# A change to a kernel

A Trainium2 kernel in raw Bass. Each change is traced through the code before it is run; then its result is given, and at the end why.

## The inputs

From the reference program:

~~~python
D_MODEL = 1024
BATCH = 1
SEQ = 512
DEPTH = 2
N_META = 16
HG_HEADS = 8
HG_KDIM = 128
HG_VDIM = 128
HG_WIDTH = HG_HEADS * HG_VDIM
HG_QK_WIDTH = HG_HEADS * HG_KDIM
CHUNK = 16
AT_HEADS = 8
AT_HEAD_DIM = 64
AT_WIDTH = AT_HEADS * 2 * AT_HEAD_DIM
MIX_WIDTH = HG_WIDTH + AT_WIDTH
Q_BLOCK = 128
ROPE_THETA = 10000.0
NORM_EPS = 1e-6
F_FLOOR = 1e-30
IN_COLS = (HG_QK_WIDTH, HG_QK_WIDTH, HG_QK_WIDTH, HG_WIDTH, HG_WIDTH,
           AT_WIDTH, AT_WIDTH, AT_WIDTH, AT_WIDTH)
IN_WIDTH = 9216
kernel_name = "hymba_hgrn2_diffattn_encoder"
_drawn_inputs = setup_inputs
def setup_inputs(seed: int = 0) -> dict:
    key = jax.random.key(seed)
    ks = jax.random.split(key, 10)
    f32 = jnp.float32
    return {
        "x": jax.random.normal(ks[0], (BATCH, SEQ, D_MODEL), f32),
        "meta_tokens": jax.random.normal(ks[1], (N_META, D_MODEL), f32),
        "norm_g": 1.0 + 0.02 * jax.random.normal(ks[2], (DEPTH, D_MODEL), f32),
        "w_in": jax.random.normal(ks[3], (DEPTH, D_MODEL, IN_WIDTH), f32) * D_MODEL ** -0.5,
        "hg_lb_logits": jax.random.normal(ks[4], (DEPTH, 2, HG_QK_WIDTH), f32),
        "hg_norm_g": 1.0 + 0.02 * jax.random.normal(ks[5], (DEPTH, HG_VDIM), f32),
        "diff_lambda": 0.1 * jax.random.normal(ks[6], (DEPTH, 4, AT_HEAD_DIM), f32),
        "diff_subln_g": 1.0 + 0.02 * jax.random.normal(ks[7], (DEPTH, 2 * AT_HEAD_DIM), f32),
        "w_out": jax.random.normal(ks[8], (DEPTH, MIX_WIDTH, D_MODEL), f32) * MIX_WIDTH ** -0.5,
        "final_norm_g": 1.0 + 0.02 * jax.random.normal(ks[9], (D_MODEL,), f32),
    }
def setup_inputs(seed=0):
    import zlib
    import numpy as np
    out = dict(_drawn_inputs(seed))
    spreads = {}
    factors = {'hg_norm_g': 4.737, 'diff_subln_g': 6.23, 'final_norm_g': 2.855}
    for name, (base, spread) in spreads.items():
        noise = np.random.default_rng([zlib.crc32(name.encode()), seed]).standard_normal(out[name].shape)
        drawn = base * np.exp(spread * noise) if base else spread * noise
        out[name] = jnp.asarray(drawn.astype(out[name].dtype))
    for name, factor in factors.items():
        out[name] = (out[name] * factor).astype(out[name].dtype)
    return out
~~~

## The kernel

This version passes the check below. Parts that the changes do not touch are left out, as marked.

~~~python
import math
from contextlib import ExitStack
import concourse.bass as bass
import numpy as np
from concourse import mybir
P = 128
DEPTH = 2
D_MODEL = 1024
N_META = 16
SEQ = 512
T = N_META + SEQ
HALF = T // 2
HG_HEADS = 8
AT_HEADS = 8
AT_HEAD_DIM = 64
HEADS = HG_HEADS + AT_HEADS
KT = D_MODEL // P
IN_TILES = 9216 // P
OUT_TILES = D_MODEL // P
NORM_EPS = 1e-6
F_FLOOR = 1e-30
ROPE_THETA = 10000.0
N_CHUNKS = SEQ // P
LEVELS = 8
META_LEVELS = 5
HG_TILES = ("zf", "zb", "q", "v", "g")
AT_TILES = ("aq", "ak", "av", "ag")
# ... lines 28 to 30 left out
for _m in (2, 4, 8, 16, 32, 64, 128):
    TOTALS_AT[_m] = _at
    _at += T // _m
TOTALS = _at
# ... lines 35 to 66 stand in the diff
    f32 = mybir.dt.float32
# ... lines 68 to 75 left out
    with ctx:
        def sb(name, shape, dt=f32):
            return ctx.enter_context(nc.sbuf_tensor(name, shape, dt))
        def sem(name):
            return ctx.enter_context(nc.semaphore(name))
# ... lines 81 to 83 left out
        mix_hi = sb("mix_hi", [P, 8, T], f32r)
        mix_lo = sb("mix_lo", [P, 8, T], f32r)
# ... lines 86 to 89 left out
        ident = sb("ident", [P, P])
        ones = sb("ones", [P, P])
# ... lines 92 to 102 left out
        lam = sb("lam", [P, DEPTH])
        stage = sb("stage", [P, 2, 2, T])
        gate_f = sb("gate_f", [P, 3, T])
        totals = sb("totals", [P, 3, TOTALS])
        decay = sb("decay", [P, 4, T])
        qkk = sb("qkk", [P, 2, 3, T])
        qk_dec = sb("qk_dec", [P, 2, 2, T])
        gates = sb("gates", [P, 2, T])
        v_t = sb("v_t", [P, T])
        v_main = sb("v_main", [P, N_CHUNKS, P])
        v_meta = sb("v_meta", [N_META, P])
        cols = sb("cols", [P, 2 * N_CHUNKS + 2, P])
        state_f = sb("state_f", [P, N_CHUNKS, P])
# ... lines 116 to 124 stand in the diff
        proj = [ctx.enter_context(nc.psum_tensor(f"proj{i}", [P, 2, 512], f32)) for i in range(2)]
        pair = ctx.enter_context(nc.psum_tensor("pair", [P, 2, 512], f32))
        main = ctx.enter_context(nc.psum_tensor("main", [P, 512], f32))
        meta = ctx.enter_context(nc.psum_tensor("meta", [P, 512], f32))
# ... lines 129 to 132 left out
        ones_set = sem("ones_set")
        hi_cut = sem("hi_cut")
        lo_cut = sem("lo_cut")
        unit_done = sem("unit_done")
        evacuated = [sem(f"evacuated{i}") for i in range(2)]
        stage_read = sem("stage_read")
        decay_set = sem("decay_set")
        qk_ready = sem("qk_ready")
        level_done = sem("level_done")
# ... lines 142 to 144 left out
        v_ready = sem("v_ready")
        k_turned = sem("k_turned")
        k_ready = sem("k_ready")
        kv_done = sem("kv_done")
# ... lines 149 to 155 stand in the diff
        mix_lo_ready = sem("mix_lo_ready")
# ... lines 157 to 159 left out
        p_ready = sem("p_ready")
# ... lines 161 to 163 left out
        pv_read = sem("pv_read")
# ... lines 165 to 172 left out
        act_step = sem("act_step")
        dve_step = sem("dve_step")
        halves = (slice(0, HALF), slice(HALF, T))
        both = slice(0, HALF)
        def chunk(c):
            return slice(N_META + c * P, N_META + (c + 1) * P)
        def evac_count(t):
            return t // 2 + 1
        def two(ap):
            return ap.rearrange("p (h n) -> p h n", h=2)
# ... lines 183 to 214 left out
            sp.wait_ge(out_stored, 16 * KT)
# ... lines 216 to 223 stand in the diff
                                   w_hi[:, u % N_CUT, :, :].bitcast(f32), ALU.subtract)\
# ... lines 225 to 241 stand in the diff
            for l in range(DEPTH):
                base = l * LAYER_UNITS
                def follow(units):
                    for i in units:
                        if base + i + N_CUT < DEPTH * LAYER_UNITS:
                            cut_low(base + i + N_CUT)
# ... lines 248 to 259 stand in the diff
            own = [0]
            def step(ins):
                own[0] += 1
                ins.then_inc(act_step, 1)
                return own[0]
            def cut_high(u):
                act.wait_ge(raw_in[u % N_RAW], 16 * (u // N_RAW + 1))
                if u >= N_CUT:
                    act.wait_ge(unit_done, u - N_CUT + 1)
                act.activation(w_hi[:, u % N_CUT, :, :], w_raw[:, u % N_RAW, :, :], ACT.Copy)\
                    .then_inc(hi_cut, 1)
            def square_h(n, k):
                if n == 0:
                    act.wait_ge(x_in, 16 * (KT + 1))
                else:
                    t = (n - 1) * LAYER_UNITS + OUT_B + k
                    act.wait_ge(evacuated[t % 2], evac_count(t))
# ... lines 277 to 288 stand in the diff
                    act.wait_ge(u_ready, l * KT + k + 1)
# ... lines 290 to 296 stand in the diff
                    act.wait_ge(unit_done, t + 1)
                else:
                    act.wait_ge(unit_done, t + 1)
                    use = (l * HEADS + c) * 3 + STAGE_USE.get(what, 0)
                    if what not in ("q", "v", "av") and use >= 2:
                        act.wait_ge(stage_read, use - 1)
                    a, b = two(stage[:, use % 2, 0, :]), two(stage[:, use % 2, 1, :])
                    done = evacuated[t % 2]
                    if what in ("zf", "zb"):
                        step(act.activation(a, src, ACT.Sigmoid))
                        act.activation(b, src, ACT.Sigmoid, scale=-1.0).then_inc(done, 1)
                    elif what == "q":
                        act.activation(two(qkk[:, c % 2, 0, :]), src, ACT.Copy).then_inc(done, 1)
                    elif what in ("v", "av"):
                        act.activation(two(v_t[:, :]), src, ACT.Copy).then_inc(done, 1)
                    elif what in ("g", "ag"):
# ... lines 313 to 316 left out
                        act.activation(b, src, ACT.Copy).then_inc(done, 1)
# ... lines 318 to 323 left out
            def copy_v(n):
                act.wait_ge(v_turned, n + 1)
                step(act.activation(v_main[:, :, :], main[:, :].rearrange("p (c n) -> p c n", c=4), ACT.Copy))
                act.activation(v_meta[:, :], meta[0:N_META, 0:P], ACT.Copy).then_inc(v_ready, 1)
            def hgrn(l, c, s):
# ... lines 329 to 335 stand in the diff
                    act.wait_ge(k_turned, 2 * g + 2)
                    step(act.activation(cols[:, 4:7, :],
# ... lines 338 to 351 stand in the diff
                if s == 0:
                    copy_v(n)
                if i < 5:
                    rows = P if i < 4 else N_META
                    if comp == 0 and i >= 2:
                        act.wait_ge(p_ready, a * 5 + i - 1)
                    act.wait_ge(max_ready, a * 10 + 2 * i + comp + 1)
                    act.activation(two(decay[0:rows, 2 * (i % 2) + comp, :]), pair[0:rows, :, both],
                                   ACT.Exp, bias=neg_max[0:rows, i % 2, comp:comp + 1],
# ... lines 361 to 372 stand in the diff
                    act.wait_ge(p_turned, a * 5 + j + 1)
                    step(act.activation(cols[:, 0:4, 0:rows],
                                        main[:, :].rearrange("p (c n) -> p c n", c=4)[:, :, 0:rows],
# ... lines 376 to 393 stand in the diff
                square_h(0, k)
            for u in range(N_RAW, N_CUT):
                cut_high(u)
            for l in range(DEPTH):
                cut_u(l)
                if l == 0:
                    act.wait_ge(lb_max, 1)
                    act.activation(lb_work[:, 0:2, :], lb_work[:, 0:2, :], ACT.Exp).then_inc(lb_exp, 1)
                    act.wait_ge(lb_max, 2)
# ... lines 403 to 416 stand in the diff
            cut_u(DEPTH)
        @block.vector
        def _(dve):
            own = [0]
            def step(ins):
                own[0] += 1
                ins.then_inc(dve_step, 1)
                return own[0]
            def after(w):
                dve.wait_ge(dve_step, w)
            def prepare_lower_bounds():
# ... lines 428 to 453 left out
                for l in range(DEPTH):
                    init = 0.8 - 0.6 * math.exp(-0.3 * l)
# ... lines 456 to 462 stand in the diff
                w = step(dve.tensor_scalar(g_final[:, :], g_final[:, :], math.sqrt(D_MODEL), None, ALU.mult))
                after(w)
            def inverse_rms(roots):
# ... lines 466 to 472 stand in the diff
                            dve.wait_ge(u_lo_ready, l * KT + k - 4 + 1)
                        dve.scalar_tensor_tensor(qk_dec[:, (k % 4) // 2, k % 2, :], h[:, k, :],
                                                 g_in[:, l, k:k + 1], sq[:, :], ALU.mult, ALU.mult)\
                            .then_inc(u_ready, 1)
                    if k > 0:
                        j = k - 1
                        dve.wait_ge(u_hi_ready, l * KT + j + 1)
                        dve.tensor_tensor(u_lo[:, j, :], qk_dec[:, (j % 4) // 2, j % 2, :],
# ... lines 481 to 492 stand in the diff
                    dve.wait_ge(unit_done, t + 1)
                    dve.tensor_tensor(two(h[:, j, :]), two(h[:, j, :]), proj[t % 2][:, :, both], ALU.add)\
# ... lines 495 to 500 left out
                if use:
                    dve.wait_ge(stage_read, use)
# ... lines 503 to 528 left out
            def copy_level(g, lv):
                dve.wait_ge(level_done, g * LEVELS + lv + 1)
                src = pair[:, lv % 2, :].rearrange("p (c n) -> p c n", c=N_CHUNKS)
                if lv == 0:
                    dve.tensor_copy(score[:, :, :], src).then_inc(level_read, 1)
                else:
                    dve.wait_ge(level_read, g * LEVELS + lv)
                    mask = masks[:, lv, :].unsqueeze(1).to_broadcast([P, N_CHUNKS, P])
                    dve.copy_predicated(score[:, :, :], mask, src).then_inc(level_read, 1)
            def copy_meta_levels(g):
                dve.wait_ge(level_done, g * LEVELS + META_LEVELS)
                w = step(dve.tensor_copy(score_meta[:, :], meta[0:N_META, 0:N_META]))
                for lv in range(1, META_LEVELS):
# ... lines 542 to 546 left out
                    else:
                        ins.then_inc(meta_read, 1)
            last_decay = {}
            def level_products(g, c, lv):
# ... lines 551 to 557 stand in the diff
                step(dve.tensor_tensor(block_half(dst, m, 1), block_half(qkk_c[:, 0:3:2, :], m, 1),
                                       block_half(decay[:, 0:2, :], m, 1), ALU.mult))
                if lv >= 2:
                    after(last_decay["first"])
                dve.tensor_tensor(block_half(dst, m, 0), block_half(qkk_c[:, 0:2, :], m, 0),
                                  block_half(decay[:, 2:4, :], m, 0), ALU.mult).then_inc(qk_ready, 1)
                if lv >= 2:
                    after(last_decay["totals"])
                first = 0 if m < N_META else N_META
                n_pairs = (T - first) // (2 * m)
                out_at = TOTALS_AT[2 * m]
                last_decay["totals"] = step(dve.tensor_tensor(
                    totals[:, :, out_at:out_at + n_pairs],
                    block_totals(slice(0, 3), m, 0), block_totals(slice(0, 3), m, 1), ALU.mult))
                def spread(a, half):
                    t = block_totals(a, m, half)
                    return t.unsqueeze(3).to_broadcast([P, 2, n_pairs, m])
                second = block_half(decay[:, 0:2, :], m, 1)
                last_decay["second"] = step(dve.tensor_tensor(second, second, spread(slice(0, 2), 0), ALU.mult))
                firsts = block_half(decay[:, 2:4, :], m, 0)
                last_decay["first"] = step(dve.tensor_tensor(firsts, firsts, spread(slice(1, 3), 1), ALU.mult))
            def chain_states(g):
# ... lines 580 to 584 left out
                for j in range(3):
# ... lines 586 to 591 left out
                    ins = dve.scalar_tensor_tensor(state_f[:, j + 1, :], state_f[:, j, :],
                                                   totals[:, 0, at + j:at + j + 1],
                                                   pair[:, 1, (j + 1) * P:(j + 2) * P], ALU.mult, ALU.add)
                    if j < 2:
# ... lines 596 to 629 stand in the diff
                dve.wait_ge(s_done, a * 10 + 2 * i + comp + 1)
                dve.tensor_reduce(neg_max[0:rows, i % 2, comp:comp + 1], pair[0:rows, :, both],
                                  axis=mybir.AxisListType.XY, op=ALU.max, negate=True)\
                    .then_inc(max_ready, 1)
            def attend(l, c, s):
                a = l * AT_HEADS + c - HG_HEADS
# ... lines 636 to 657 stand in the diff
                    dve.wait_ge(x_in, 16 * (KT + 1))
# ... lines 659 to 667 left out
                for c in range(HEADS):
                    for s in range(steps_of(c)):
                        (hgrn if c < HG_HEADS else attend)(l, c, s)
                        for i in units_after(c, s):
# ... lines 672 to 685 stand in the diff
                    if t >= 2:
# ... lines 687 to 694 stand in the diff
                wh, wl = w_hi[:, t % N_CUT, k, :], w_lo[:, t % N_CUT, k, :]
                for w, x, p in ((wh, hi, 0), (wh, lo, 1), (wl, hi, 2)):
                    for n, cols_n in enumerate(halves):
                        ins = pe.matmul(proj[t % 2][:, n, both], w, x[:, k, cols_n],
                                        start=(k == 0 and p == 0), stop=(k == KT - 1 and p == 2))
                if k == KT - 1:
# ... lines 701 to 711 stand in the diff
                                    start=(k == 0), stop=(k == KT - 1))
                ins.then_inc(h_sq_summed, 1)
            def turn_v(l, c):
                if l == 0 and c == 0:
# ... lines 716 to 721 stand in the diff
            def level(g, c, lv):
                pe.wait_ge(qk_ready, g * 10 + lv + 1)
                if lv >= 2:
                    pe.wait_ge(level_read, g * LEVELS + lv - 1)
                q = qkk[:, c % 2, 0, :] if lv == 0 else qk_dec[:, lv % 2, 0, :]
                k = qk_dec[:, lv % 2, 1, :]
                if lv < META_LEVELS:
                    pe.matmul(meta[0:N_META, lv * N_META:(lv + 1) * N_META], k[:, 0:N_META],
                              q[:, 0:N_META], start=True, stop=True)
                for j in range(N_CHUNKS):
# ... lines 732 to 753 stand in the diff
                        ins = pe.transpose(pair[:, 0, j * P:(j + 1) * P], qk_dec[:, 0, 1, chunk(j)],
                                           ident[:, :])
                    ins.then_inc(k_turned, 1)
                    pe.wait_ge(qk_ready, g * 10 + 10)
                    pe.wait_ge(level_read, g * LEVELS + 8)
                    pe.wait_ge(meta_read, g + 1)
                    for j in range(N_CHUNKS - 1):
# ... lines 761 to 767 stand in the diff
                                        start=True, stop=True)
                    ins.then_inc(kv_done, 1)
                    pe.wait_ge(k_ready, 2 * g + 2)
                    pe.matmul(pair[:, 1, 0:P], cols[0:N_META, 7, :], v_meta[:, :], start=True, stop=True)
                    for j in range(N_CHUNKS - 1):
# ... lines 773 to 801 stand in the diff
                    part = slice(comp * AT_HEAD_DIM, (comp + 1) * AT_HEAD_DIM)
                    if s > 0:
                        pe.wait_ge(exp_done, a * 10 + s)
                    for b, keys in enumerate(halves):
                        ins = pe.matmul(pair[0:rows, b, both], qkk[part, c % 2, 0, cs],
                                        qkk[part, c % 2, 1, keys], start=True, stop=True)
                    ins.then_inc(s_done, 1)
                if comp == 0 and 2 <= i < 7:
                    j = i - 2
# ... lines 811 to 835 stand in the diff
                for i in range(len(HG_TILES)):
                    for k in range(KT):
                        piece(l, i, k)
                for c in range(HEADS):
# ... lines 840 to 847 stand in the diff
                sum_squares(l + 1, OUT_TILES - 1)
def packed_weights(w_in, w_out):
    units = np.empty((DEPTH * LAYER_UNITS, P, KT, P), w_in.dtype)
# ... lines 851 to 857 stand in the diff
# ... lines 858 to 866 left out
    level = np.zeros((P, P), np.int64)
# ... lines 868 to 870 left out
    inv = np.float32(ROPE_THETA) ** (-np.arange(0, AT_HEAD_DIM, 2, dtype=np.float32) / np.float32(AT_HEAD_DIM))
# ... lines 872 to 874 left out
    pair = (row % AT_HEAD_DIM) // 2
    rope[:, 0] = np.cos(ang)[pair]
    rope[:, 1] = np.sin(ang)[pair] * np.where(row % 2 == 0, -1.0, 1.0)[:, None]
    return masks, np.eye(P, dtype=np.float32), rope
# ... lines 879 to 909 left out
~~~

## The check

Each version is built for the chip and then run in the instruction-level simulator with its race detector on. The run must end, and the outputs must be finite and agree with the reference within bounds. A version can fail by a data race, a semaphore race, a deadlock, NaN or inf, wrong values, a read of memory that it has not written, or a refusal by the build. The simulator fills memory that was never written with NaN and refuses most reads of bytes that still belong to an earlier tile.

## Change 1, to the kernel above

~~~diff
--- before.py
+++ after.py
@@ -35,32 +35,34 @@
 def layer_units():
     units = []
     for c in range(HEADS):
+        units += [(what, c, i, c - 1) for i, what in enumerate(HG_TILES if c < HG_HEADS else AT_TILES)]
         if c == HG_HEADS + 1:
-            units += [("outA", c, j) for j in range(OUT_TILES)]
-        units += [(what, c, i) for i, what in enumerate(HG_TILES if c < HG_HEADS else AT_TILES)]
-    return units + [("outB", HEADS, j) for j in range(OUT_TILES)]
+            units += [("outA", c, j, c - 1) for j in range(OUT_TILES)]
+    return units + [("outB", HEADS, j, HEADS - 1) for j in range(OUT_TILES)]
 UNITS = layer_units()
 LAYER_UNITS = len(UNITS)
-FIRST_UNIT = {c: next(i for i, u in enumerate(UNITS) if u[1] == c and u[0] not in ("outA", "outB"))
-              for c in range(HEADS)}
+FIRST_UNIT = {c: next(i for i, u in enumerate(UNITS) if u[1] == c and u[0] != "outA") for c in range(HEADS)}
+OUT_A_END = max(i for i, u in enumerate(UNITS) if u[0] == "outA") + 1
 OUT_B = LAYER_UNITS - OUT_TILES
-HG_STEPS = 1 + LEVELS + 4
-AT_STEPS = 2 * 7 + 1
+HG_STEPS = 2 + LEVELS + 3
+AT_STEPS = 2 * 6 + 1
+EARLY_K = KT - 1
+EARLY_FED = EARLY_K + 4
 def steps_of(c):
     return HG_STEPS if c < HG_HEADS else AT_STEPS
 def fed_units(c):
-    if c == HEADS - 1:
-        return OUT_B, OUT_B
-    first = FIRST_UNIT[c] + (len(HG_TILES) if c < HG_HEADS else len(AT_TILES))
-    last = FIRST_UNIT[c + 1] + (len(HG_TILES) if c + 1 < HG_HEADS else len(AT_TILES))
-    return first, last
+    fed = [i for i, u in enumerate(UNITS) if u[3] == c]
+    return fed[0], fed[-1] + 1
 def pieces_by(c, s):
     if s < 0:
         return 0
     first, last = fed_units(c)
-    return (s + 1) * (last - first) * KT // steps_of(c)
+    pieces = EARLY_FED if c == HEADS - 1 else (last - first) * KT
+    return (s + 1) * pieces // steps_of(c)
 def units_after(c, s):
     first, _ = fed_units(c)
+    if c == HEADS - 1:
+        return range(0)
     return range(first + pieces_by(c, s - 2) // KT, first + pieces_by(c, s - 1) // KT)
 def encoder_trunk(nc, x_t, w_units, norm_g, lb_logits, hg_gain, lambdas, at_gain, final_g,
                   level_masks, identity, rope, out_t):
@@ -116,9 +118,14 @@
         state_b = sb("state_b", [P, N_CHUNKS, P])
         score = sb("score", [P, N_CHUNKS, P])
         score_meta = sb("score_meta", [N_META, N_META])
-        o_t = sb("o_t", [P, T])
+        o_rows = sb("o_rows", [P, N_CHUNKS + 1, P])
+        o_sq = sb("o_sq", [P, N_CHUNKS + 1, P])
+        o_sums = sb("o_sums", [P, N_CHUNKS + 1])
+        o_inv = sb("o_inv", [P, N_CHUNKS + 1])
+        minus_half = sb("minus_half", [P, N_CHUNKS + 1])
+        mixed_t = sb("mixed_t", [P, T])
         sq = sb("sq", [P, T])
-        eps_count = sb("eps_count", [P, 2])
+        eps_count = sb("eps_count", [P, 1])
         neg_max = sb("neg_max", [P, 2, 2])
         row_sum = sb("row_sum", [P, 2, 2])
         row_inv = sb("row_inv", [P, 2, 2])
@@ -149,7 +156,12 @@
         states_ready = sem("states_ready")
         o_done = sem("o_done")
         sq_ready = sem("sq_ready")
-        sq_summed = sem("sq_summed")
+        o_taken = sem("o_taken")
+        sums_set = sem("sums_set")
+        o_inv_ready = sem("o_inv_ready")
+        o_scaled = sem("o_scaled")
+        o_turned = sem("o_turned")
+        pool_step = sem("pool_step")
         root_ready = sem("root_ready")
         mixed = sem("mixed")
         mix_hi_ready = sem("mix_hi_ready")
@@ -216,8 +228,9 @@
         @block.gpsimd
         def _(pool):
             pool.memset(ones[:, :], 1.0).then_inc(ones_set, 1)
-            pool.memset(eps_count[:, 0:1], D_MODEL * NORM_EPS).then_inc(ones_set, 1)
-            pool.memset(eps_count[:, 1:2], P * NORM_EPS).then_inc(ones_set, 1)
+            pool.memset(eps_count[:, :], D_MODEL * NORM_EPS).then_inc(ones_set, 1)
+            pool.memset(o_sums[:, :], 0.0).then_inc(ones_set, 1)
+            pool.memset(minus_half[:, :], -0.5).then_inc(ones_set, 1)
             def cut_low(u):
                 pool.wait_ge(hi_cut, u + 1)
                 pool.tensor_tensor(w_lo[:, u % N_CUT, :, :], w_raw[:, u % N_RAW, :, :],
@@ -225,17 +238,23 @@
                     .then_inc(lo_cut, 1)
             def set_decay(l, c):
                 g = l * HG_HEADS + c
-                pool.wait_ge(stage_read, 3 * (l * HEADS + c) + 2)
                 if g > 0:
                     pool.wait_ge(qk_ready, 10 * g)
                 pool.memset(decay[:, 1, :], 1.0).then_inc(decay_set, 1)
                 pool.memset(decay[:, 3, :], 1.0).then_inc(decay_set, 1)
-                pool.tensor_copy(decay[:, 0, :], gate_f[:, 0, :]).then_inc(decay_set, 1)
-                pool.tensor_copy(decay[:, 2, :], gate_f[:, 1, :]).then_inc(decay_set, 1)
-            def cut_mixed(l, c):
-                pool.wait_ge(mix_hi_ready, l * HEADS + c + 1)
-                pool.tensor_tensor(mix_lo[:, c % 8, :], o_t[:, :],
-                                   mix_hi[:, c % 8, :].bitcast(f32), ALU.subtract)\
+            def invert_rms(n):
+                pool.wait_ge(sq_ready, n + 1)
+                if n > 0:
+                    pool.wait_ge(o_scaled, n)
+                pool.tensor_scalar(o_inv[:, :], o_sums[:, :], P * NORM_EPS, None, ALU.add)\
+                    .then_inc(pool_step, 1)
+                pool.wait_ge(pool_step, n + 1)
+                pool.tensor_tensor(o_inv[:, :], o_inv[:, :], minus_half[:, :], ALU.pow)\
+                    .then_inc(o_inv_ready, 1)
+            def cut_mixed(n):
+                pool.wait_ge(mix_hi_ready, n + 1)
+                pool.tensor_tensor(mix_lo[:, n % 8, :], mixed_t[:, :],
+                                   mix_hi[:, n % 8, :].bitcast(f32), ALU.subtract)\
                     .then_inc(mix_lo_ready, 1)
             for u in range(N_CUT):
                 cut_low(u)
@@ -248,12 +267,16 @@
                 follow(range(len(HG_TILES)))
                 set_decay(l, 0)
                 for c in range(HEADS):
+                    n = l * HEADS + c
                     for s in range(steps_of(c)):
+                        if s == 3 and c > 0:
+                            cut_mixed(n - 1)
                         follow(units_after(c, s))
                     follow(units_after(c, steps_of(c)))
                     if c + 1 < HG_HEADS:
                         set_decay(l, c + 1)
-                    cut_mixed(l, c)
+                    invert_rms(n)
+                cut_mixed(l * HEADS + HEADS - 1)
                 follow(range(OUT_B, LAYER_UNITS))
         @block.scalar
         def _(act):
@@ -277,12 +300,18 @@
                 if k >= 4:
                     act.wait_ge(h_sq_summed, n * KT + k - 4 + 1)
                 act.activation(decay[:, k % 4, :], h[:, k, :], ACT.Square).then_inc(h_sq, 1)
-            def root(eps):
-                act.activation(two(sq[:, :]), pair[:, :, both], ACT.Sqrt, bias=eps_count[:, eps:eps + 1])\
+            def root():
+                act.activation(two(sq[:, :]), pair[:, :, both], ACT.Sqrt, bias=eps_count[:, :])\
                     .then_inc(root_ready, 1)
+            def set_decay(l, c):
+                g = l * HG_HEADS + c
+                act.wait_ge(stage_read, 3 * (l * HEADS + c) + 2)
+                if g > 0:
+                    act.wait_ge(qk_ready, 10 * g)
+                act.activation(decay[:, 0:4:2, :], gate_f[:, 0:2, :], ACT.Copy).then_inc(decay_set, 1)
             def cut_u(l):
                 act.wait_ge(h_sq_summed, (l + 1) * KT)
-                root(0)
+                root()
                 if l == DEPTH:
                     return
                 for k in range(KT):
@@ -290,7 +319,7 @@
                     act.activation(u_hi[:, k, :], qk_dec[:, (k % 4) // 2, k % 2, :], ACT.Copy)\
                         .then_inc(u_hi_ready, 1)
             def evacuate(l, i):
-                what, c, j = UNITS[i]
+                what, c, j, _ = UNITS[i]
                 t = l * LAYER_UNITS + i
                 src = proj[t % 2][:, :, both]
                 if what in ("outA", "outB"):
@@ -329,7 +358,7 @@
                 n, g = l * HEADS + c, l * HG_HEADS + c
                 if s == 0:
                     copy_v(n)
-                if s == LEVELS + 1:
+                if s == LEVELS + 2:
                     act.wait_ge(k_turned, 2 * g + 1)
                     act.activation(cols[:, 0:4, :], pair[:, 0, :].rearrange("p (c n) -> p c n", c=4),
                                    ACT.Copy).then_inc(k_ready, 1)
@@ -338,14 +367,23 @@
                                         pair[:, 1, 0:3 * P].rearrange("p (c n) -> p c n", c=3), ACT.Copy))
                     act.activation(cols[0:N_META, 7, :], meta[0:N_META, 0:P], ACT.Copy)\
                         .then_inc(k_ready, 1)
-                if s == LEVELS + 3:
+                if s == HG_STEPS - 1:
                     if n > 0:
-                        act.wait_ge(mix_lo_ready, n)
+                        act.wait_ge(o_turned, n)
                     act.wait_ge(o_done, g + 1)
-                    step(act.activation(o_t[:, N_META:T], main[:, :], ACT.Copy))
-                    w = step(act.activation(o_t[:, 0:N_META], meta[:, 0:N_META], ACT.Copy))
-                    act.wait_ge(act_step, w)
-                    act.activation(sq[:, :], o_t[:, :], ACT.Square).then_inc(sq_ready, 1)
+                    step(act.activation(o_rows[:, 0:N_CHUNKS, :],
+                                        main[:, :].rearrange("p (c n) -> p c n", c=4), ACT.Copy))
+                    act.activation(o_rows[0:N_META, N_CHUNKS, :], meta[0:N_META, 0:P], ACT.Copy)\
+                        .then_inc(o_taken, 1)
+                    act.wait_ge(o_taken, n + 1)
+                    for j in range(N_CHUNKS + 1):
+                        rows = P if j < N_CHUNKS else N_META
+                        ins = act.activation(o_sq[0:rows, j, :], o_rows[0:rows, j, :], ACT.Square,
+                                             accum_out=o_sums[0:rows, j:j + 1])
+                        if j < N_CHUNKS:
+                            step(ins)
+                        else:
+                            ins.then_inc(sq_ready, 1)
             def attend(l, c, s):
                 n, a = l * HEADS + c, l * AT_HEADS + c - HG_HEADS
                 i, comp = s // 2, s % 2
@@ -361,12 +399,21 @@
                                    accum_out=row_sum[0:rows, i % 2, comp:comp + 1]).then_inc(exp_done, 1)
                 if comp == 0 and 2 <= i < 7:
                     j = i - 2
-                    cs = chunk(j) if j < 4 else slice(0, N_META)
                     rows = P if j < 4 else N_META
                     if j == 0:
-                        act.wait_ge(mix_lo_ready, n)
+                        act.wait_ge(o_turned, n)
                     act.wait_ge(pv_done, a * 5 + j + 1)
-                    act.activation(o_t[:, cs], meta[:, 0:rows], ACT.Copy).then_inc(pv_read, 1)
+                    inv = row_inv[0:rows, j % 2, 0:1]
+                    act.activation(o_rows[0:rows, j, :], meta[0:rows, 0:P], ACT.Copy, scale=inv)\
+                        .then_inc(pv_read if j < 4 else o_taken, 1)
+                    if j < 4:
+                        act.wait_ge(pv_read, a * 4 + j + 1)
+                    else:
+                        act.wait_ge(o_taken, n + 1)
+                    act.activation(o_sq[0:rows, j, :], o_rows[0:rows, j, :], ACT.Square,
+                                   accum_out=o_sums[0:rows, j:j + 1]).then_inc(act_step if j < 4 else sq_ready, 1)
+                    if j < 4:
+                        own[0] += 1
                 if comp == 1 and 1 <= i < 6:
                     j = i - 1
                     rows = P if j < 4 else N_META
@@ -376,18 +423,13 @@
                                         ACT.Copy))
                     act.activation(cols[0:N_META, 4, 0:rows], meta[0:N_META, 0:rows], ACT.Copy)\
                         .then_inc(pt_ready, 1)
-                if s == 13:
-                    act.wait_ge(pv_read, 5 * (a + 1))
-                    act.activation(sq[:, :], o_t[:, :], ACT.Square).then_inc(sq_ready, 1)
             def round_mixed(l, c):
                 n = l * HEADS + c
-                act.wait_ge(sq_summed, n + 1)
-                root(1)
                 if c >= HG_HEADS:
-                    act.wait_ge(unit_done, l * LAYER_UNITS + FIRST_UNIT[HG_HEADS + 1])
+                    act.wait_ge(unit_done, l * LAYER_UNITS + OUT_A_END)
                 act.wait_ge(mixed, n + 1)
-                act.activation(mix_hi[:, c % 8, :], o_t[:, :], ACT.Copy).then_inc(mix_hi_ready, 1)
-            act.wait_ge(ones_set, 3)
+                act.activation(mix_hi[:, c % 8, :], mixed_t[:, :], ACT.Copy).then_inc(mix_hi_ready, 1)
+            act.wait_ge(ones_set, 4)
             for u in range(N_RAW):
                 cut_high(u)
             for k in range(KT):
@@ -403,14 +445,19 @@
                     act.activation(lam_sum[:, :, :], lam_sum[:, :, :], ACT.Exp).then_inc(lb_exp, 1)
                 for i in range(len(HG_TILES)):
                     evacuate(l, i)
+                set_decay(l, 0)
                 for c in range(HEADS):
                     for s in range(steps_of(c)):
                         (hgrn if c < HG_HEADS else attend)(l, c, s)
+                        if s == 3 and c > 0:
+                            round_mixed(l, c - 1)
                         for i in units_after(c, s):
                             evacuate(l, i)
                     for i in units_after(c, steps_of(c)):
                         evacuate(l, i)
-                    round_mixed(l, c)
+                    if c + 1 < HG_HEADS:
+                        set_decay(l, c + 1)
+                round_mixed(l, HEADS - 1)
                 for i in range(OUT_B, LAYER_UNITS):
                     evacuate(l, i)
                     square_h(l + 1, i - OUT_B)
@@ -456,7 +503,7 @@
                     w = step(dve.tensor_tensor(lam[:, l:l + 1], lam_sum[:, l, 0:1], lam_sum[:, l, 1:2],
                                                ALU.subtract))
                     after(w)
-                    step(dve.tensor_scalar(lam[:, l:l + 1], lam[:, l:l + 1], init, None, ALU.add))
+                    step(dve.tensor_scalar(lam[:, l:l + 1], lam[:, l:l + 1], -1.0, -init, ALU.mult, ALU.add))
                     step(dve.tensor_scalar(g_at[:, l:l + 1], g_at[:, l:l + 1],
                                            math.sqrt(P) * (1.0 - init) * 0.5, None, ALU.mult))
                 step(dve.tensor_scalar(g_hg[:, :], g_hg[:, :], math.sqrt(P), None, ALU.mult))
@@ -466,7 +513,7 @@
                 dve.wait_ge(root_ready, roots)
                 return step(dve.reciprocal(sq[:, :], sq[:, :]))
             def norm_u(l):
-                after(inverse_rms(l * (HEADS + 1) + 1))
+                after(inverse_rms(l + 1))
                 for k in range(KT + 1):
                     if k < KT:
                         if k >= 4:
@@ -481,12 +528,12 @@
                                           u_hi[:, j, :].bitcast(f32), ALU.subtract)\
                             .then_inc(u_lo_ready, 1)
             def norm_out():
-                after(inverse_rms(DEPTH * (HEADS + 1) + 1))
+                after(inverse_rms(DEPTH + 1))
                 for k in range(KT):
                     dve.scalar_tensor_tensor(u_out(k), h[:, k, N_META:T], g_final[:, k:k + 1],
                                              sq[:, N_META:T], ALU.mult, ALU.mult).then_inc(out_ready, 1)
             def follow(l, i):
-                what, c, j = UNITS[i]
+                what, c, j, _ = UNITS[i]
                 t = l * LAYER_UNITS + i
                 n = l * HEADS + c
                 if what in ("outA", "outB"):
@@ -551,7 +598,7 @@
                 m = 2 ** (lv - 1)
                 qkk_c, dst = qkk[:, c % 2, :, :], qk_dec[:, lv % 2, :, :]
                 if lv == 1:
-                    dve.wait_ge(decay_set, 4 * (g + 1))
+                    dve.wait_ge(decay_set, 3 * (g + 1))
                 if lv >= 2:
                     dve.wait_ge(level_done, g * LEVELS + lv - 1)
                     after(last_decay["second"])
@@ -596,34 +643,56 @@
                         wf = step(ins)
                     else:
                         ins.then_inc(states_ready, 1)
-            def finish_head(l, c):
+            def scale_output(n):
+                dve.wait_ge(o_inv_ready, n + 1)
+                rows = o_rows[:, 0:N_CHUNKS, :]
+                step(dve.tensor_tensor(rows, rows, o_inv[:, 0:N_CHUNKS].unsqueeze(2)
+                                       .to_broadcast([P, N_CHUNKS, P]), ALU.mult))
+                rows = o_rows[0:N_META, N_CHUNKS, :]
+                dve.tensor_scalar(rows, rows, o_inv[0:N_META, N_CHUNKS:N_CHUNKS + 1], None, ALU.mult)\
+                    .then_inc(o_scaled, 1)
+            def gate_output(l, c):
                 n = l * HEADS + c
-                w = inverse_rms(l * (HEADS + 1) + c + 2)
                 gain = g_hg[:, l:l + 1] if c < HG_HEADS else g_at[:, l:l + 1]
-                after(w)
-                w = step(dve.scalar_tensor_tensor(o_t[:, :], o_t[:, :], gain, sq[:, :], ALU.mult, ALU.mult))
-                after(w)
+                dve.wait_ge(o_turned, n + 1)
                 dve.wait_ge(stage_read, 3 * n + 3)
-                dve.tensor_tensor(o_t[:, :], o_t[:, :], gates[:, c % 2, :], ALU.mult).then_inc(mixed, 1)
+                if n > 0:
+                    dve.wait_ge(mix_lo_ready, n)
+                step(dve.scalar_tensor_tensor(mixed_t[:, 0:N_META], meta[:, 0:N_META], gain,
+                                              gates[:, c % 2, 0:N_META], ALU.mult, ALU.mult))
+                dve.scalar_tensor_tensor(mixed_t[:, N_META:T], main[:, :], gain,
+                                         gates[:, c % 2, N_META:T], ALU.mult, ALU.mult).then_inc(mixed, 1)
             def hgrn(l, c, s):
-                g = l * HG_HEADS + c
-                if s == 1:
-                    dve.wait_ge(stage_read, 3 * (l * HEADS + c) + 2)
+                n, g = l * HEADS + c, l * HG_HEADS + c
+                if s == 0:
+                    dve.wait_ge(stage_read, 3 * n + 2)
+                    if c > 0:
+                        dve.wait_ge(o_done, g)
                     dve.tensor_tensor(qk_dec[:, 0, 1, :], qkk[:, c % 2, 1, :], qkk[:, c % 2, 2, :],
                                       ALU.add).then_inc(qk_ready, 1)
-                elif 1 < s <= LEVELS:
+                elif s == 1:
+                    level_products(g, c, 1)
+                    if c > 0:
+                        scale_output(n - 1)
+                elif s == 2:
+                    if c > 0:
+                        gate_output(l, c - 1)
+                elif s <= LEVELS:
                     level_products(g, c, s - 1)
-                    copy_level(g, s - 2)
-                    if s - 2 == META_LEVELS:
+                    copy_level(g, s - 3)
+                    if s - 3 == META_LEVELS - 1:
                         copy_meta_levels(g)
                 elif s == LEVELS + 1:
+                    dve.wait_ge(level_done, g * LEVELS + 7)
                     after(last_decay["first"])
                     dve.tensor_tensor(qk_dec[:, 0, :, :], qkk[:, c % 2, 0:3:2, :], decay[:, 0:2, :],
                                       ALU.mult).then_inc(qk_ready, 1)
+                    copy_level(g, LEVELS - 2)
+                elif s == LEVELS + 2:
                     copy_level(g, LEVELS - 1)
                     dve.tensor_tensor(qk_dec[:, 1, :, :], qkk[:, c % 2, 0:2, :], decay[:, 2:4, :],
                                       ALU.mult).then_inc(qk_ready, 1)
-                elif s == LEVELS + 2:
+                elif s == LEVELS + 3:
                     chain_states(g)
             def row_max(a, i, comp):
                 rows = P if i < 4 else N_META
@@ -636,22 +705,25 @@
                 i, comp = s // 2, s % 2
                 if i < 5:
                     row_max(a, i, comp)
+                if s == 1:
+                    scale_output(l * HEADS + c - 1)
+                elif s == 2:
+                    gate_output(l, c - 1)
                 if comp == 0 and 1 <= i < 6:
                     j = i - 1
                     r = slice(0, P if j < 4 else N_META)
                     dve.wait_ge(exp_done, a * 10 + 2 * j + 2)
                     w = step(dve.reciprocal(row_inv[r, j % 2, :], row_sum[r, j % 2, :]))
                     after(w)
-                    w = step(dve.tensor_scalar(row_inv[r, j % 2, 1:2], row_inv[r, j % 2, 1:2],
-                                               lam[r, l:l + 1], None, ALU.mult))
-                    after(w)
-                    e0, e1 = decay[r, 2 * (j % 2), :], decay[r, 2 * (j % 2) + 1, :]
-                    w = step(dve.tensor_scalar(e1, e1, row_inv[r, j % 2, 1:2], None, ALU.mult))
+                    w = step(dve.scalar_tensor_tensor(row_inv[r, j % 2, 1:2], row_inv[r, j % 2, 1:2],
+                                                      lam[r, l:l + 1], row_sum[r, j % 2, 0:1],
+                                                      ALU.mult, ALU.mult))
                     if j >= 2:
                         dve.wait_ge(p_turned, a * 5 + j - 1)
                     after(w)
-                    dve.scalar_tensor_tensor(qk_dec[r, j % 2, 0, :], e0, row_inv[r, j % 2, 0:1], e1,
-                                             ALU.mult, ALU.subtract).then_inc(p_ready, 1)
+                    e0, e1 = decay[r, 2 * (j % 2), :], decay[r, 2 * (j % 2) + 1, :]
+                    dve.scalar_tensor_tensor(qk_dec[r, j % 2, 0, :], e1, row_inv[r, j % 2, 1:2], e0,
+                                             ALU.mult, ALU.add).then_inc(p_ready, 1)
             prepare = True
             for l in range(DEPTH):
                 if prepare:
@@ -672,14 +744,15 @@
                             follow(l, i)
                     for i in units_after(c, steps_of(c)):
                         follow(l, i)
-                    finish_head(l, c)
+                scale_output(l * HEADS + HEADS - 1)
+                gate_output(l, HEADS - 1)
                 for i in range(OUT_B, LAYER_UNITS):
                     follow(l, i)
             norm_out()
         @block.tensor
         def _(pe):
             def piece(l, i, k):
-                what, c, j = UNITS[i]
+                what, c, j, _ = UNITS[i]
                 t = l * LAYER_UNITS + i
                 if k == 0:
                     pe.wait_ge(lo_cut, t + 1)
@@ -687,8 +760,8 @@
                         pe.wait_ge(evacuated[t % 2], evac_count(t - 2))
                     if what == "outA":
                         pe.wait_ge(mix_lo_ready, l * HEADS + HG_HEADS)
-                    if what == "outB":
-                        pe.wait_ge(mix_lo_ready, (l + 1) * HEADS)
+                if i == OUT_B:
+                    pe.wait_ge(mix_lo_ready, l * HEADS + HG_HEADS + k + 1)
                 if i == 0:
                     pe.wait_ge(u_lo_ready, l * KT + k + 1)
                 hi, lo = (mix_hi, mix_lo) if what in ("outA", "outB") else (u_hi, u_lo)
@@ -701,11 +774,12 @@
                     ins.then_inc(unit_done, 1)
             def feed(l, c, s):
                 first, _ = fed_units(c)
+                in_unit = EARLY_K if c == HEADS - 1 else KT
                 for q in range(pieces_by(c, s - 1), pieces_by(c, s)):
-                    piece(l, first + q // KT, q % KT)
+                    piece(l, first + q // in_unit, q % in_unit)
             def sum_squares(n, k):
                 if n == 0 and k == 0:
-                    pe.wait_ge(ones_set, 3)
+                    pe.wait_ge(ones_set, 4)
                 pe.wait_ge(h_sq, n * KT + k + 1)
                 for b, cols_n in enumerate(halves):
                     ins = pe.matmul(pair[:, b, both], ones[:, :], decay[:, k % 4, cols_n],
@@ -716,6 +790,8 @@
                     pe.wait_ge(consts_in, 16 * 8)
                 t = l * LAYER_UNITS + FIRST_UNIT[c] + (3 if c < HG_HEADS else 2)
                 pe.wait_ge(evacuated[t % 2], evac_count(t))
+                if l * HEADS + c > 0:
+                    pe.wait_ge(o_taken, l * HEADS + c)
                 for j in range(N_CHUNKS):
                     pe.transpose(main[:, j * P:(j + 1) * P], v_t[:, chunk(j)], ident[:, :])
                 pe.transpose(meta[0:N_META, 0:P], v_t[:, 0:N_META], ident[:, :]).then_inc(v_turned, 1)
@@ -732,22 +808,26 @@
                     ins = pe.matmul(pair[:, lv % 2, j * P:(j + 1) * P], k[:, chunk(j)], q[:, chunk(j)],
                                     start=True, stop=True)
                 ins.then_inc(level_done, 1)
-            def sum_head_squares(n):
-                pe.wait_ge(sq_ready, n + 1)
-                for b, cols_n in enumerate(halves):
-                    ins = pe.matmul(pair[:, b, both], ones[:, :], sq[:, cols_n], start=True, stop=True)
-                ins.then_inc(sq_summed, 1)
+            def turn_output(n):
+                pe.wait_ge(o_scaled, n + 1)
+                for j in range(N_CHUNKS):
+                    pe.transpose(main[:, j * P:(j + 1) * P], o_rows[:, j, :], ident[:, :])
+                pe.transpose(meta[:, 0:N_META], o_rows[0:N_META, N_CHUNKS, :], ident[0:N_META, 0:N_META])\
+                    .then_inc(o_turned, 1)
             def hgrn(l, c, s):
                 n, g = l * HEADS + c, l * HG_HEADS + c
                 if s == 0:
                     turn_v(l, c)
-                elif s <= LEVELS:
-                    if s == 1:
-                        pe.wait_ge(v_ready, n + 1)
-                        if n > 0:
-                            pe.wait_ge(mixed, n)
-                    level(g, c, s - 1)
-                elif s == LEVELS + 1:
+                elif s == 1:
+                    pe.wait_ge(v_ready, n + 1)
+                    if c > 0:
+                        turn_output(n - 1)
+                elif s < LEVELS + 2:
+                    if s == 2 and c > 0:
+                        pe.wait_ge(mixed, n)
+                        pe.wait_ge(states_ready, g)
+                    level(g, c, s - 2)
+                elif s == LEVELS + 2:
                     pe.wait_ge(qk_ready, g * 10 + 9)
                     pe.wait_ge(level_read, g * LEVELS + 7)
                     for j in range(N_CHUNKS):
@@ -761,7 +841,7 @@
                         pe.transpose(pair[:, 1, j * P:(j + 1) * P], qk_dec[:, 1, 1, chunk(j)], ident[:, :])
                     pe.transpose(meta[0:N_META, 0:P], qk_dec[:, 1, 1, 0:N_META], ident[:, :])\
                         .then_inc(k_turned, 1)
-                elif s == LEVELS + 2:
+                elif s == LEVELS + 3:
                     pe.wait_ge(k_ready, 2 * g + 1)
                     for j in range(N_CHUNKS):
                         ins = pe.matmul(pair[:, 0, j * P:(j + 1) * P], cols[:, j, :], v_main[:, j, :],
@@ -773,29 +853,31 @@
                         ins = pe.matmul(pair[:, 1, (j + 1) * P:(j + 2) * P], cols[:, 4 + j, :],
                                         v_main[:, j, :], start=True, stop=True)
                     ins.then_inc(kv_done, 1)
-                elif s == LEVELS + 3:
+                else:
                     pe.wait_ge(states_ready, g + 1)
                     for j in range(N_CHUNKS):
                         out = main[:, j * P:(j + 1) * P]
-                        pe.matmul(out, v_main[:, j, :], score[:, j, :], start=True, stop=False)
-                        pe.matmul(out, state_f[:, j, :], qk_dec[:, 0, 0, chunk(j)], start=False,
+                        pe.matmul(out, score[:, j, :], v_main[:, j, :], start=True, stop=False)
+                        pe.matmul(out, qk_dec[:, 0, 0, chunk(j)], state_f[:, j, :], start=False,
                                   stop=(j == 3))
                         if j < 3:
-                            pe.matmul(out, state_b[:, j + 1, :], qk_dec[:, 1, 0, chunk(j)],
+                            pe.matmul(out, qk_dec[:, 1, 0, chunk(j)], state_b[:, j + 1, :],
                                       start=False, stop=True)
-                    out = meta[:, 0:N_META]
-                    pe.matmul(out, v_meta[:, :], score_meta[:, :], start=True, stop=False)
-                    pe.matmul(out, state_b[:, 0, :], qk_dec[:, 1, 0, 0:N_META], start=False, stop=True)\
+                    out = meta[0:N_META, 0:P]
+                    pe.matmul(out, score_meta[:, :], v_meta[:, :], start=True, stop=False)
+                    pe.matmul(out, qk_dec[:, 1, 0, 0:N_META], state_b[:, 0, :], start=False, stop=True)\
                         .then_inc(o_done, 1)
-                else:
-                    sum_head_squares(n)
             def attend(l, c, s):
                 n, a = l * HEADS + c, l * AT_HEADS + c - HG_HEADS
                 i, comp = s // 2, s % 2
                 if s == 0:
                     turn_v(l, c)
                     pe.wait_ge(stage_read, 3 * n + 2)
-                    pe.wait_ge(mixed, n)
+                    if c == HG_HEADS:
+                        pe.wait_ge(states_ready, (l + 1) * HG_HEADS)
+                if s == 1:
+                    pe.wait_ge(v_ready, n + 1)
+                    turn_output(n - 1)
                 if i < 5:
                     rows = P if i < 4 else N_META
                     cs = chunk(i) if i < 4 else slice(0, N_META)
@@ -811,25 +893,23 @@
                     rows = P if j < 4 else N_META
                     pe.wait_ge(pt_ready, a * 5 + j + 1)
                     for kk in range(4):
-                        pe.matmul(meta[:, 0:rows], v_main[:, kk, :], cols[:, kk, 0:rows],
+                        pe.matmul(meta[0:rows, 0:P], cols[:, kk, 0:rows], v_main[:, kk, :],
                                   start=(kk == 0), stop=False)
-                    pe.matmul(meta[:, 0:rows], v_meta[:, :], cols[0:N_META, 4, 0:rows],
+                    pe.matmul(meta[0:rows, 0:P], cols[0:N_META, 4, 0:rows], v_meta[:, :],
                               start=False, stop=True).then_inc(pv_done, 1)
                 if comp == 1 and 1 <= i < 6:
                     j = i - 1
                     rows = P if j < 4 else N_META
                     if j == 0:
-                        pe.wait_ge(v_ready, n + 1)
+                        pe.wait_ge(mixed, n)
                     else:
-                        pe.wait_ge(pv_read, a * 5 + j)
+                        pe.wait_ge(pv_read, a * 4 + j)
                     pe.wait_ge(p_ready, a * 5 + j + 1)
                     p = qk_dec[0:rows, j % 2, 0, :]
                     for kk in range(4):
                         pe.transpose(main[:, kk * P:kk * P + rows], p[:, chunk(kk)], ident[0:rows, 0:rows])
                     pe.transpose(meta[0:N_META, 0:rows], p[:, 0:N_META], ident[0:rows, 0:rows])\
                         .then_inc(p_turned, 1)
-                if s == AT_STEPS - 1:
-                    sum_head_squares(n)
             for k in range(KT):
                 sum_squares(0, k)
             for l in range(DEPTH):
@@ -840,8 +920,12 @@
                     for s in range(steps_of(c)):
                         (hgrn if c < HG_HEADS else attend)(l, c, s)
                         feed(l, c, s)
+                for k in range(EARLY_FED - EARLY_K, EARLY_K):
+                    piece(l, OUT_B + 1, k)
+                pe.wait_ge(o_taken, (l + 1) * HEADS)
+                turn_output(l * HEADS + HEADS - 1)
                 for j in range(OUT_TILES):
-                    for k in range(KT):
+                    for k in range(EARLY_K if j < 2 else 0, KT):
                         piece(l, OUT_B + j, k)
                     if j > 0:
                         sum_squares(l + 1, j - 1)
@@ -851,7 +935,7 @@
     turn = np.arange(P).reshape(2, 2, 32).transpose(0, 2, 1).reshape(P)
     group = {"q": 0, "zf": 1, "zb": 2, "v": 3, "g": 4, "aq": 5, "ak": 6, "av": 7, "ag": 8}
     for l in range(DEPTH):
-        for i, (what, c, j) in enumerate(UNITS):
+        for i, (what, c, j, _) in enumerate(UNITS):
             if what in ("outA", "outB"):
                 rows = slice(0, D_MODEL) if what == "outA" else slice(D_MODEL, 2 * D_MODEL)
                 tile = w_out[l][rows, j * P:(j + 1) * P]
~~~

### Trace

1. The hunks in order.
 - Units: 4-tuples with a feeding head. outA now follows head 9's tiles. `HG_STEPS` is 13, `AT_STEPS` goes from 15 to 13, and head 15 feeds 11 early outB pieces.
 - SBUF: `o_t` becomes `o_rows`, `o_sq`, `o_sums`, `o_inv`, `minus_half`, `mixed_t`. `eps_count` is one column.
 - Semaphores: `o_taken`, `sums_set`, `o_inv_ready`, `o_scaled`, `o_turned`, `pool_step` are new; `sq_summed` goes.
 - Pool: four `ones_set` increments, two `decay_set` memsets per head, `invert_rms` with `ALU.pow`, and a later `cut_mixed`.
 - Scalar: `set_decay`, token-row output evacuation, squares with `accum_out`, and a later `round_mixed`.
 - Vector: `lam` negated, `scale_output`/`gate_output` moved into the next head, level steps shifted, and a new softmax combination.
 - PE: operands of the output matmuls swapped, `turn_output` added, outB started early.
 - Packing: the tuple unpack only.

2. Units. For c=8 the fed units are head 9's four tiles plus 8 outA, contiguous, 96 pieces over 13 steps. `pieces_by(8,3)` is 29 and `pieces_by(8,4)` is 36, so outA (piece 32) starts in s=4. Its wait `l * HEADS + HG_HEADS` needs `cut_mixed(7)`, placed at s=3 of head 8. That order is consistent if s=3 is reached. For c=15, q=0..10 with `in_unit`=7 gives unit OUT_B k=0..6 and OUT_B+1 k=0..3. The later loop does k=4..6, and the final loop k=7. No piece is lost or repeated.

3. `decay_set`. The pool adds 2 and scalar 1 per head; vector waits `3 * (g + 1)`. Can an early increment of g+1 fill the count? Both producers wait `qk_ready` at 10 times the head number. Head g gives 1 (s=0), 7 (lv 1..7), 1 (s=9) and 1 (s=10), which is 10. So none runs ahead. The pool lost its `stage_read` wait; at l=1, c=0 does the memset hit `decay` while `sum_squares` reads it? `follow(range(5))` comes first. It waits `hi_cut` for base+4+N_CUT, and that `cut_high` waits `unit_done` of base+4, which comes after the norm. Closed.

4. Level pipeline. Vector does lv 1 at s=1, lv 2..7 at s=3..8 with copies 0..5, copy 6 at s=9 and copy 7 at s=10. PE does levels 0..7 at s=2..9. At s=9 vector rewrites `qk_dec[:, 0, :, :]` after `level_done` 7, so level 6 has finished reading it. At s=10 it rewrites slot 1 after `copy_level` 7 has waited for `level_done` 8. PE level lv needs `level_read` lv-1, already supplied by earlier copies. No stall here.

5. Output hand-off between HG heads. In head c, PE s=1 does `turn_output(n - 1)`, waiting `o_scaled` ≥ n. Vector s=1 does `level_products(g, c, 1)` and then `scale_output(n - 1)`. Does the product need PE work that follows `turn_output`? At lv 1 it waits only `decay_set`; the `level_done` wait is under `lv >= 2`. So vector reaches `scale_output`, whose `o_inv_ready` comes from the pool after scalar's `sq_ready`. PE then turns, vector gates at s=2, and PE waits `mixed` n before level 0 writes `meta`. Sound for heads 1 to 7.

6. Output values. `pe.matmul(out, score[:, j, :], v_main[:, j, :]...)` gives query rows by value columns, since a matmul computes `lhsT.T @ rhs`, and the state terms agree. `o_sums` column 4 is zeroed on all partitions before scalar writes 16 of them; the `ones_set` wait of 4 orders that. Softmax: e0 + e1·(−λ·inv1·sum0), later scaled by inv0, equals the old difference. The Trainium skill does not say whether `ALU.pow` is accepted on the pool.

7. The same hand-off at the first attention head: l=0, c=8, n=8, a=0.
 PE s=0: `turn_v`, waits, then scores for i=0, comp=0, so `s_done` becomes 1. The s=0 feed does not touch `s_done`.
 PE s=1, in program order:
 `if s == 1:` / `pe.wait_ge(v_ready, n + 1)` / `turn_output(n - 1)`, and only afterwards `if i < 5:` with the comp=1 matmuls and `ins.then_inc(s_done, 1)`.
 `turn_output(7)` begins with `pe.wait_ge(o_scaled, n + 1)`, that is, `o_scaled` ≥ 8.

8. Who raises `o_scaled` to 8? Heads 0..6 were scaled during heads 1..7, giving 7. The eighth is vector's `scale_output(l * HEADS + c - 1)` = `scale_output(7)` in attention s=1. Vector's order there is:
 `if i < 5:` / `row_max(a, i, comp)` and then `if s == 1:` / `scale_output(...)`.
 With i=0 and comp=1, `row_max` first executes `dve.wait_ge(s_done, a * 10 + 2 * i + comp + 1)`, that is, `s_done` ≥ 2.
 So vector waits for the second score increment, which PE issues after `turn_output(7)`; and `turn_output(7)` waits for the `o_scaled` that vector issues after `row_max`.

9. Can anything break the cycle? `s_done` is incremented in the printed code only after the score matmuls in PE's `attend`. `o_scaled` is incremented only in `scale_output`, called at HG s=1, attention s=1 and the layer end. A wait holds its own engine's later instructions, and each engine has one instruction stream (the Trainium skill's architecture page: engines have separate streams and synchronize only through semaphores). Vector's s=1 has no alternative path to `scale_output`. PE cannot reach the comp=1 matmul without passing the wait. The cycle is closed on every schedule, and scalar and pool then stall behind it.

10. Remaining places, briefly. `row_inv` slot reuse: the write for j+2 waits the exp of i=j+2, comp=1, which scalar issues after evacuating j, so it is ordered. `o_rows` reuse waits `o_turned`. `mixed_t` reuse waits `mix_lo_ready`. OUT_B and OUT_B+1 stay open together in `proj[0]` and `proj[1]`, separate banks. SBUF grows by about 5 KiB; the total cannot be formed, because the weight buffer depths are left out.

11. Weighing. Heads 0 to 7 of layer 0 run cleanly in everything traced. At head 8, s=1, PE and vector wait on each other: `o_scaled` ≥ 8 against `s_done` ≥ 2, whatever the timing. Build refusals over `ALU.pow` or space are only possible, with nothing printed to support them. The forecast is a deadlock in the first attention head.

Verdict before the run: it deadlocks (chance of passing: 3 in 100).

### Result

The version deadlocked.

~~~text
DeadlockException: Deadlock detected!
simulate(): machine quiescent with 55 timeline(s) still parked — deadlock:
  core 0 I-10384: parked on SemWait { wait: SyncWait { sync_type: semaphore, id: 128, ant_name: Some("o_scaled"), wait_mode: sem_ge_imm, wait_value: Some(8), wait_reg: None }, receive_overhead_ns: 29 }
  core 0 I-1571: parked on SemWait { wait: SyncWait { sync_type: semaphore, id: 136, ant_name: Some("max_ready"), wait_mode: sem_ge_imm, wait_value: Some(2), wait_reg: None }, receive_overhead_ns: 8 }
~~~

## Trying a fix

Steps 8 and 9 found it. The `o_scaled` 8 wait is PE's in `turn_output(7)`; the `max_ready` 2 wait is scalar's, behind vector's `row_max`. The message shows two of 55 timelines. `scale_output` must precede that `row_max`; `gate_output` at s=2 closes no such cycle.

~~~diff
--- before.py
+++ after.py
@@ -704,9 +704,9 @@
                 a = l * AT_HEADS + c - HG_HEADS
                 i, comp = s // 2, s % 2
+                if s == 1:
+                    scale_output(l * HEADS + c - 1)
                 if i < 5:
                     row_max(a, i, comp)
-                if s == 1:
-                    scale_output(l * HEADS + c - 1)
-                elif s == 2:
+                if s == 2:
                     gate_output(l, c - 1)
                 if comp == 0 and 1 <= i < 6:
~~~

`scale_output(7)` then waits only for `o_inv_ready` 8, which rests on head 7's squares and the pool, not on the second score. PE can turn head 7, issue that score and release `row_max`. At s=2, PE's scores need only `exp_done` 2, and `mixed` is awaited at s=3, after `gate_output`. No count or space changes. The first run never reached the rest of attention or the early outB pieces, so a hidden fault there is the main risk. Chance of passing: 82 in 100.

The patched version passed the check.

The run confirms that the swap in vector's `attend` ends the deadlock and that nothing behind it fails the check; the patched version was not run on a chip. It cures the fault and keeps the whole change. What it gives up is that `row_max` at s=1 now comes after `scale_output`. The try's "must precede" is too strict: PE's `turn_output(n - 1)` could instead follow the comp=1 scores; no run tested that.

## Why change 1 failed

The decisive rule is one of program order: a wait holds back everything later on its own engine, so two engines whose waits each need the other's later instruction never move. Before change 1, `finish_head` ran at the end of each head, ahead of the next head's `row_max`. The cycle needs no particular timing, so a chip would hang too (not run).

The trace in hindsight. The forecast was right. Steps 7 to 9 decided it, and the message agrees with step 9, which has scalar stalling behind the cycle.

The patched version differs from the failing one only in the order inside vector's `attend`, so its pass settles two open doubts as far as build and simulator go: `ALU.pow` on the pool in step 6 and the space in step 10, where the growth recounts from the printed shapes to 5176 bytes per partition. Step 10's total rested on left-out buffer depths and was left open. No second fault showed.

To carry over. When work from the end of one iteration is moved into the next on several engines, write out the order of waits and increments per engine for each kind of iteration, and check that no engine waits on a new-iteration result before issuing the moved step that the producer awaits ahead of that result. Here the order held for the HG heads and failed at the first attention head.
